# A change to a kernel

A Trainium2 kernel in raw Bass. Each change is traced through the code before it is run; then its result is given, and at the end why.

## The inputs

From the reference program:

~~~python
D_MODEL = 1024
BATCH = 1
SEQ = 1024
DEPTH = 2
CTX_LEN = 256
GRID_W = 64
WIN_HEADS = 8
WIN_KV_HEADS = 2
WIN_GROUP = WIN_HEADS // WIN_KV_HEADS
WIN_HEAD_DIM = 64
WINDOW = 128
BAND_BLOCK = 128
MLA_HEADS = 8
MLA_Q_RANK = 384
MLA_KV_RANK = 256
MLA_NOPE_DIM = 64
MLA_ROPE_DIM = 32
MLA_V_DIM = 64
QUERY_BLOCK = 128
N_EXPERTS = 16
CAPACITY_FACTOR = 2
EXPERT_FF = 1024
ROPE_THETA = 10000.0
LN_EPS = 1e-5
RMS_EPS = 1e-6
NEG_INF = -1e30
ALPHA = (2 * DEPTH) ** 0.25
BETA = (8 * DEPTH) ** -0.25
N_BRANCH = 2
WIN_Q_W = WIN_HEADS * WIN_HEAD_DIM
WIN_KV_W = WIN_KV_HEADS * WIN_HEAD_DIM
MLA_OUT_W = MLA_HEADS * MLA_V_DIM
WIN_SCALE = WIN_HEAD_DIM ** -0.5
MLA_SCALE = (MLA_NOPE_DIM + MLA_ROPE_DIM) ** -0.5
KEY_SIZES = [WIN_KV_W, WIN_KV_W, MLA_KV_RANK, MLA_ROPE_DIM]
QUERY_SIZES = [WIN_Q_W, MLA_Q_RANK, N_BRANCH * D_MODEL]
KEY_COLS = sum(KEY_SIZES)
IN_COLS = KEY_COLS + sum(QUERY_SIZES)
kernel_name = "hybrid_dit_gqa_mla_ecmoe"
_drawn_inputs = setup_inputs
def setup_inputs(seed: int = 0) -> dict:
    key = jax.random.key(seed)
    ks = jax.random.split(key, 24)
    f32 = jnp.float32
    L, D = DEPTH, D_MODEL
    def nrm(k, shape, scale):
        return jax.random.normal(k, shape, f32) * scale
    def gain(k, shape):
        return 1.0 + 0.02 * jax.random.normal(k, shape, f32)
    return {
        "x": nrm(ks[0], (BATCH, SEQ, D), 1.0),
        "c": nrm(ks[1], (BATCH, D), 1.0),
        "ctx": nrm(ks[2], (BATCH, CTX_LEN, D), 1.0),
        "c_ctx": nrm(ks[3], (D,), 1.0),
        "w_ada": nrm(ks[4], (L, D, 6 * D), 0.5 * D ** -0.5),
        "b_ada": nrm(ks[5], (L, 6 * D), 0.02),
        "w_in": nrm(ks[6], (L, D, IN_COLS), D ** -0.5),
        "attn_sink": nrm(ks[7], (L, WIN_HEADS), 0.5),
        "mla_q_norm": gain(ks[8], (L, MLA_Q_RANK)),
        "mla_kv_norm": gain(ks[9], (L, MLA_KV_RANK)),
        "w_uq": nrm(ks[10], (L, MLA_Q_RANK, MLA_HEADS * (MLA_NOPE_DIM + MLA_ROPE_DIM)), MLA_Q_RANK ** -0.5),
        "w_ukv": nrm(ks[11], (L, MLA_KV_RANK, MLA_HEADS * (MLA_NOPE_DIM + MLA_V_DIM)), MLA_KV_RANK ** -0.5),
        "w_oa": nrm(ks[12], (L, WIN_Q_W, D), WIN_Q_W ** -0.5),
        "w_ob": nrm(ks[13], (L, MLA_OUT_W, D), MLA_OUT_W ** -0.5),
        "w_out": nrm(ks[14], (L, D, D), BETA * D ** -0.5),
        "ln1_g": gain(ks[15], (L, D)),
        "ln1_b": nrm(ks[16], (L, D), 0.02),
        "w_router": nrm(ks[17], (L, D, N_EXPERTS), D ** -0.5),
        "w_exp_gate": nrm(ks[18], (L, N_EXPERTS, D, EXPERT_FF), D ** -0.5),
        "w_exp_up": nrm(ks[19], (L, N_EXPERTS, D, EXPERT_FF), D ** -0.5),
        "w_exp_down": nrm(ks[20], (L, N_EXPERTS, EXPERT_FF, D), BETA * EXPERT_FF ** -0.5),
        "ln2_g": gain(ks[21], (L, D)),
        "ln2_b": nrm(ks[22], (L, D), 0.02),
    }
def setup_inputs(seed=0):
    import zlib
    import numpy as np
    out = dict(_drawn_inputs(seed))
    spreads = {}
    factors = {'ctx': 8.0,
     'c_ctx': 4.205,
     'b_ada': 8.0,
     'attn_sink': 64.0,
     'mla_q_norm': 8.0,
     'mla_kv_norm': 8.0,
     'w_uq': 8.0,
     'w_oa': 2.807,
     'w_ob': 2.815}
    for name, (base, spread) in spreads.items():
        noise = np.random.default_rng([zlib.crc32(name.encode()), seed]).standard_normal(out[name].shape)
        drawn = base * np.exp(spread * noise) if base else spread * noise
        out[name] = __import__('jax').numpy.asarray(drawn.astype(out[name].dtype))
    for name, factor in factors.items():
        out[name] = (out[name] * factor).astype(out[name].dtype)
    return out
~~~

## The kernel

This version passes the check below. Parts that the changes do not touch are left out, as marked.

~~~python
from contextlib import ExitStack
import concourse.bass as bass
import numpy as np
from concourse import mybir
F32 = mybir.dt.float32
U32 = mybir.dt.uint32
ALU = mybir.AluOpType
ACT = mybir.ActivationFunctionType
AX = mybir.AxisListType
P = 128
D = 1024
KD = D // P
CTX, SEQ = 256, 1024
TOK = CTX + SEQ
# ... lines 15 to 21 left out
E, FF = 16, 1024
CAP_L, CAP_C = 2 * SEQ // E, 2 * CTX // E
# ... lines 24 to 32 left out
    def __init__(self, sems, before=None):
        self.sems, self.before = sems, before or {}
# ... lines 35 to 38 left out
def layer_counts(tiles, chunks, ctx):
    g = 1 + ctx
    n = dict(wp_in=16, wk_in=2 * 16, wq_in=16, wu_in=2 * 16, tab_in=16, q_in0=(ctx + 4) * 32, q_in1=(ctx + 4) * 32, mk_in0=4 * 16, mk_in1=4 * 32, m_in=64, hT_in0=16, hT_in1=16, hT_in2=16, mw_in0=KD * 40, mw_in1=KD * 40,
             wo_in=16, lnc_in=5 * 16, m5_in=16 * (2 + 4 * ctx), z_in0=16 * (tiles - ctx), z_in1=16 * ctx, gb2_in=32, out_st=16 * tiles)
# ... lines 43 to 58 left out
    n |= {k: 8 * E for k in "au yt".split()} | {k: 9 * E for k in "sil act".split()}
# ... lines 60 to 63 left out
def build(nc, a, out):
    with ExitStack() as ctx:
# ... lines 66 to 71 left out
        x1_d = dram("x_mid", (TOK, D))
        z_d = dram("moe_sum", (TOK, D))
        xs_d = dram("x_next", (TOK, D))
# ... lines 75 to 77 left out
        def at(off, *dims):
            n = int(np.prod(dims))
            assert off + n <= WORDS, (off, dims)
            v = arena[:, off:off + n]
            if len(dims) == 1:
                return v
            names = "abcd"[:len(dims)]
            return v.rearrange(f"p ({' '.join(names)}) -> p {' '.join(names)}", **{c: d for c, d in zip(names, dims)})
# ... lines 86 to 92 left out
        R = 512
# ... lines 94 to 114 left out
        xb = at(R + 16896, D)
# ... lines 116 to 153 left out
        w_o = at(R, KD, D)
        xr = at(O, D)
        zt = at(O + 1024, D)
        xn = at(O + 2048, D)
        x1t = at(O + 3072, D)
# ... lines 159 to 161 left out
        zs = at(O + 6144, D)
        gb1 = at(O + 7168, 2, D)
        m2b = at(O + 20480, 2, D)
# ... lines 165 to 172 left out
        idxf = at(O + 25408, 32)
        cand = at(O + 25440, 64)
        rev = at(O + 25504, P)
        affc = at(O + 25088, TC, E)
        lnc = at(O + 25152, 2 * KD)
        lng = at(O + 25168, 2, 2, KD)
        pick = at(O + 25632, 3, E)
        ctxr = at(O + 26000, 2, CTX)
        valc = at(O + 25728, CAP_C)
        idc8 = at(O + 25760, CAP_C).bitcast(U32)
        idcf = at(O + 25792, CAP_C)
        idxT = at(O + 27904, 2, E).bitcast(U32)
        affS = at(O + 27936, 2, E)
        icur = at(O + 27968, 8).bitcast(U32)
        xg = at(O + 10240, D)
        xgc = at(O + 11264, D)
        xgT = at(O + 12288, KD, 160)
        actT = at(O + 13568, KD, 160)
        m5c = at(O + 27648, 256)
        first_rows = at(O + 27648, P)
        first = at(O + 27776, 2).bitcast(U32)
        affC = affS[:, 1, :]
        idxC = at(O + 27984, E).bitcast(U32)
        colb = at(O + 26770, 2)
        four = at(O + 26512, 2, 4, CAP_C)
        Y = at(O + 16128, D)
        Yc = at(O + 17152, 256)
        silb = at(O + 18176, 2, 160)
        m5h = at(O + 9216, 512)
        TW = at(O, 4, 2, 4, 256)
        SA = at(O + 8192, 4, 4, 64)
        UU = at(O + 14848, 4, 256)
        pk2 = at(O + 28000, 2, E)
        idx2 = at(O + 28032, 2, E).bitcast(U32)
        aff2 = at(O + 28064, 2, E)
        hcol = at(O + 28096, 2)
        ring = at(R, RING, KD, 256)
        z2 = at(O + 19584, 2, D)
# ... lines 211 to 216 stand in the diff
        pairs2 = at(O + 26752, 2, P)
        idxo = at(O + 28098, 2, 2).bitcast(U32)
        zsum, zneg, zsq, zroot, zrs, znm = (at(O + 9728 + 8 * i, SEQ // P) for i in range(6))
        fbn = at(O + 9776, 4, 6)
        fst = at(O + 9800, 4, 2)
        fcp = at(O + 9808, 2, 4, 2)
# ... lines 223 to 229 stand in the diff
        CH = [[(0, 256), (256, 512), (768, 512)], [(256, 512), (768, 512)]]
        NCH = [len(c) for c in CH]
        NG, NS = [8, 7], [7, 6]
        NN = [CAP_L + CAP_C, CAP_L]
        def sems(names):
            return {n: ctx.enter_context(nc.semaphore(n)) for n in names}
        G = Sems(sems("id_in const_in cond_in cT bT silc big0 big1 big2 big3 warm adS adR adA ada_in0 ada_in1 ada pr fz rowc mod_st0 mod_st1 modr_in modT modT_cp mod1 bars".split()))
        counts = layer_counts(TT, NCH[0], 1)
        own = sems(counts)
        L = [Sems(own), Sems(own, counts)]
        block = ctx.enter_context(nc.Block())
        def x_rows(l, t):
            if l:
                return xs_d[ds(t * P, P), :]
            if isinstance(t, int) and t < TC:
                return a["ctx"][0, t * P:(t + 1) * P, :]
            return a["x"][0, ds((t - TC) * P, P), :]
        def tiles(eng, body, first=0):
            for t in range(first, TC):
                body(t, t, False)
            with eng.Fori(TC, TT - 1) as t:
                body(t, t, False)
            body(TT - 1, TT - 1, True)
        def kind(t):
            return 1 if isinstance(t, int) and t < TC else 0
        def mod_bc(l, v, part):
            r = (v * 6 + part) * KD
            return mod_d[l, r:r + KD, :].rearrange("(o k) p -> o (k p)", o=1).to_broadcast([P, D])
        def led_pairs(l, eng, lead, body):
            lead(0, None if l == 0 else 0)
            if l == 0:
                body(0, 0, None, 0)
            for i in range(3):
                body(i + 1 - l, TC + i * 2, i, i + 1)
            body(4 - l, TC + 6, 3, None)
        def of(l, lp, ctx, full):
            return 0 if lp is None else ctx * (1 - l) + full * lp
        def after(lp, n, lp_next):
            if n < 7:
                return lp, n + 1
            return (lp_next, 8) if lp_next is not None else None
# ... lines 271 to 280 left out
        def tr_count(l, lp, n, part, ci):
            full = lp is not None
            return of(l, lp, 24, 72) + n % 8 * (9 if full else 3) + "AWB".index(part) * (3 if full else 1) + ci + 1
        def pa_count(l, lp, n, k):
            return of(l, lp, 24, 48) + n % 8 * (6 if lp is not None else 3) + k
# ... lines 286 to 289 left out
        def last_copy(lp):
            return 6 if lp is not None else 3
        def sM_count(l, lp, n, part, ci):
            full = lp is not None
# ... lines 294 to 312 left out
        def ending(l, e):
            return e - (E - 2) if l == DEPTH - 1 and isinstance(e, int) and e >= E - 2 else None
        def group(b):
            return range(EARLY, SEQ // P) if b else range(EARLY)
        @block.sync
        def _(sp):
# ... lines 319 to 323 left out
            ld(brow[0:2 * KD, :], a["b_ada"][0, 0:2 * D].rearrange("(k p) -> k p", p=P), G["cond_in"])
            ld(xb, x_rows(0, 0), L[0]["x_in"])
            for i in range(4):
                ld(adA[:, i], a["w_ada"][0].rearrange("(k p) n -> p k n", p=P)[:, :, i * 512:(i + 1) * 512], G[f"big{i}"])
# ... lines 328 to 353 left out
            for l in range(DEPTH):
                s = L[l]
                for free, dst, src, sem in proj_weights(l):
                    if l:
                        sp.wait_ge(*L[l - 1]("au", 8 * (E - 1) + free))
# ... lines 359 to 363 left out
                def keep_x(t):
                    sp.wait_ge(*L[0]("g2", t + 1))
                    ld(xs_d[ds(t * P, P), :], xb, L[0]["out_st"])
# ... lines 367 to 396 left out
                if l:
                    sp.wait_ge(*L[0]("out_st", 16 * TT))
# ... lines 399 to 423 left out
                def weights(i, then=None):
                    for u in range(2):
# ... lines 426 to 428 left out
                        wg = w[:, :, C_G:C_G + 2 * D].rearrange("p k (g n) -> p k g n", g=2)
# ... lines 430 to 477 left out
                ld(gb1[:, 0, :], a["ln1_g"][l:l + 1, :].to_broadcast([P, D]), s["lnc_in"])
                ld(gb1[:, 1, :], a["ln1_b"][l:l + 1, :].to_broadcast([P, D]), s["lnc_in"])
# ... lines 480 to 530 left out
                    next_ada(9, 11, 0)
                    for c in range(9, 10):
                        ada_store(1, c, 1 - c % 2)
                    sp.wait_ge(*s("gat", 32))
                    for c in (2, 3):
                        ring_load(0, c)
                    sp.wait_ge(G["ada"], 8 + 11)
                    for c in (6, 7):
                        ring_load(0, c)
                    for c in range(10, 12):
                        ada_store(1, c, 1 - c % 2)
                    for c in (8, 9):
                        ring_load(0, c)
                    sp.wait_ge(G["mod_st0"], 4 * 32 + 9 * 32)
                    sp.wait_ge(G["mod_st1"], 4 * 32 + 3 * 32)
                    ld(mrow[0:96, :], mod_d[1], G["modr_in"])
                    ring_load(0, 11)
                    sp.wait_ge(*s("sel_cp", 1))
                    tables(1)
                else:
                    step1(TC, TC, False, ahead_loads)
                    with sp.Fori(TC + 1, TT - 1) as t:
                        step1(t, t, False)
                    step1(TT - 1, TT - 1, True)
                    sp.wait_ge(*s("y", NT[l]))
                    for c in range(RING):
                        if c not in ahead:
                            ring_load(0, c)
                def experts(e):
                    for c in range(RING):
                        if c < 8:
                            sp.wait_ge(*s("au", (e - 1) * 8 + (c // 2) * 2 + 2))
                        else:
                            sp.wait_ge(*s("yt", (e - 1) * 8 + 4))
                        ring_load(e, c)
                with sp.Fori(1, E) as e:
                    experts(e)
                if l < DEPTH - 1:
                    continue
# ... lines 570 to 582 stand in the diff
        @block.tensor
        def _(pe):
            def mms(o, pairs_, start=True, stop=True):
                n = len(pairs_)
                for i, (lt, rh) in enumerate(pairs_):
                    m = pe.matmul(o, lt, rh, start=start and i == 0, stop=stop and i == n - 1)
                return m
            def tr(o, i):
                return pe.transpose(o, i, ident)
            pe.wait_ge(G["id_in"], 16)
            pe.wait_ge(G["cond_in"], 48)
            pe.matmul(PS[:, 7, 0:16], crow[0:16, :], ident[0:16, 0:16], start=True, stop=True).then_inc(G["cT"], 1)
            pe.matmul(PS[:, 3, 0:16], brow[0:16, :], ident[0:16, 0:16], start=True, stop=True).then_inc(G["bT"], 1)
            def ada_strips(o, w, b=None):
                for k in range(KD):
                    for j in range(4):
                        m = pe.matmul(o[j * 32:(j + 1) * 32, :], silp[:, k, :], w[:, k, j * P:(j + 1) * P], start=k == 0, stop=b is None and k == KD - 1)
                if b is None:
                    m.then_inc(G["adS"], 1)
                    return
                for j in range(4):
                    m = pe.matmul(o[j * 32:(j + 1) * 32, :], onesr[0:1, :], b[0:1, j * P:(j + 1) * P], start=False, stop=True)
                m.then_inc(G["ada"], 1)
            for l in range(DEPTH):
                s = L[l]
                def x_transposes(t):
                    if l:
                        pe.wait_ge(*L[0]("g2", t + 1))
                    else:
                        pe.wait_ge(*s("x_in", (t + 1) * 16))
                    for c in range(2):
                        for k in range(4):
                            m = tr(PS[:, 4 + c, k * P:(k + 1) * P], xb[:, (c * 4 + k) * P:(c * 4 + k + 1) * P])
                        m.then_inc(s["xT"], 1)
                x_transposes(0)
                if l == 0:
                    pe.wait_ge(G["silc"], 2)
                    def columns(c):
                        pe.wait_ge(G["adR"], c + 1)
                        return tr(PS[:, 7, c * P:(c + 1) * P], adt[:, c, :])
                    for c in range(4):
                        pe.wait_ge(G[f"big{c}"], 16)
# ... lines 625 to 691 left out
                def scores(p, lp, n, part):
                    u, c, N = n // 4 % 2, n % 4, p * 8 + n
                    full = lp is not None
# ... lines 695 to 733 left out
                def transposes(p, lp, n, part, prev=None):
                    N = p * 8 + n
                    full = lp is not None
# ... lines 737 to 759 left out
                def outputs(p, lp, n):
                    u, c, N = n // 4, n % 4, p * 8 + n
                    full = lp is not None
# ... lines 763 to 1000 left out
                def expert(e, last):
# ... lines 1002 to 1004 left out
                    for f in range(KD):
# ... lines 1006 to 1018 left out
                        m.then_inc(s["au"], 1)
# ... lines 1020 to 1076 left out
        def _(act):
# ... lines 1078 to 1084 left out
            for l in range(DEPTH):
                s = L[l]
                def h_half(t, sem_val=None):
# ... lines 1088 to 1092 left out
                    for k in range(4):
                        m = A(hts[:, k, :], PS[:, 4, k * P:(k + 1) * P], ACT.Identity,
                              scale=modT[:, l, v, 1, k:k + 1], bias=modT[:, l, v, 0, k:k + 1])
                    m.then_inc(s["h_a"], 1)
                def norm_x(t):
                    q = L[0]
                    act.wait_ge(*q("st2", t + 1))
                    A(stat[:, 24:25], stat[:, 27:28], ACT.Sqrt, bias=epsc[:, 0:1]).then_inc(q["sq2"], 1)
                    act.wait_ge(*q("rs2", t + 1))
                    A(o2[:, 0, :], z2[:, 1 if isinstance(t, int) and t == 1 else 0, :], ACT.Identity, scale=stat[:, 12:13], bias=stat[:, 13:14]).then_inc(q["n2"], 1)
# ... lines 1103 to 1108 left out
                def step(t, n, last):
# ... lines 1110 to 1117 left out
                    A(stat[:, 2:3], stat[:, 0:1], ACT.Sqrt, scale=1.0 / KVR, bias=epsc[:, 1:2])
                    A(stat[:, 3:4], stat[:, 1:2], ACT.Sqrt, scale=1.0 / QR, bias=epsc[:, 1:2]).then_inc(s["rms"], 1)
# ... lines 1120 to 1146 left out
                def expo(p, lp, n, part):
                    N, st, b = p * 8 + n, stat_at(n), score_set(part, n)
                    full = lp is not None
                    if part == "W":
                        nk = 640 if full else CTX
                        for g in range(2):
                            act.wait_ge(*s("mxW", 2 * N + 1 + g))
                            A(PW[:, g * nk:(g + 1) * nk], PW[:, g * nk:(g + 1) * nk], ACT.Exp, bias=stat[:, st["negW"] + g:st["negW"] + g + 1],
# ... lines 1155 to 1161 left out
                    A(PM[:, g, 0:nk], flat(b)[:, 0:nk], ACT.Exp, bias=stat[:, st["negM"] + g:st["negM"] + g + 1],
                      accum_out=stat[:, st["sums"] + 2 + g:st["sums"] + 3 + g]).then_inc(s["pM"], 1)
                def copy_chunks(p, lp, n, part):
                    full = lp is not None
# ... lines 1166 to 1195 left out
                if l:
                    act.wait_ge(*L[0]("out_st", 16 * TT))
# ... lines 1198 to 1224 left out
                def ln_a(t, last=False):
# ... lines 1226 to 1229 left out
                    A(stat[:, 7:8], stat[:, 9:10], ACT.Sqrt, bias=epsc[:, 0:1]).then_inc(s["lnr"], 1)
                    act.wait_ge(*s("lnb", n + 1))
                    A(xn, zt, ACT.Identity, scale=stat[:, 10:11], bias=stat[:, 11:12]).then_inc(s["lnn"], 1)
# ... lines 1233 to 1242 left out
                def tr_a(t):
# ... lines 1244 to 1248 left out
                    for k in range(4):
                        m = A(h2t[:, k, :], PS[:, 2, k * P:(k + 1) * P], ACT.Identity,
                              scale=lng[:, v, 0, k:k + 1], bias=lng[:, v, 1, k:k + 1])
# ... lines 1252 to 1294 left out
                    ada_rows(7, 0, 6, 5)
                    ada_rows(8, 1, 1, 6)
                    ada_rows(9, 0, 7, 0)
                act.wait_ge(*s("sel", 2 - l))
                A(cand, PS[:, 2, 0:64], ACT.Copy).then_inc(s["sel_up"], 1)
                if l == 0:
                    ada_rows(10, 1, 2, 1)
                    ada_rows(11, 0, 8, 0)
                N = NN[l]
                def rows_a(e):
                    act.wait_ge(*s("xgT", 2 * e + 1))
                    if not (isinstance(e, int) and e == 0):
                        act.wait_ge(*s("au", e * 8))
                    for k in range(4):
                        m = A(xgT[:, k, 0:P], PS[:, 0, k * P:(k + 1) * P], ACT.Identity,
                              scale=modT[:, l, 0, 4, k:k + 1], bias=modT[:, l, 0, 3, k:k + 1])
                    if l == 0:
                        act.wait_ge(*s("xgT", 2 * e + 2))
                        for k in range(KD):
                            m = A(xgT[:, k, P:N], PS[:, 2, k * 32:(k + 1) * 32], ACT.Identity,
                                  scale=modT[:, l, 1, 4, k:k + 1], bias=modT[:, l, 1, 3, k:k + 1])
                    m.then_inc(s["xa"], 1)
                def moments_a(n):
                    act.wait_ge(G[f"big{n % EARLY}"], 32 if n < EARLY else 48)
                    A(zjunk, z_tile(n), ACT.Copy, accum_out=zsum[:, n:n + 1])
                    act.drain()
                    A(zneg[:, n:n + 1], zsum[:, n:n + 1], ACT.Copy, scale=-1.0 / D)
                    act.drain()
                    A(zjunk, z_tile(n), ACT.Square, bias=zneg[:, n:n + 1], accum_out=zsq[:, n:n + 1])
                    act.drain()
                def roots_a(b):
                    r = slice(group(b)[0], group(b)[-1] + 1)
                    A(zroot[:, r], zsq[:, r], ACT.Sqrt, scale=1.0 / D, bias=epsc[:, 0:1]).then_inc(s["sq2"], 1)
                def scaled_a(n):
                    act.wait_ge(*s("rs2", 1 if n < EARLY else 3))
                    A(z_tile(n), z_tile(n), ACT.Identity, scale=zrs[:, n:n + 1], bias=znm[:, n:n + 1]).then_inc(s["n2"], 1)
                def row_roots(slot, n):
                    act.wait_ge(*s("rs2", slot + 2))
                    A(froot[:, slot:slot + n], fvar[:, slot:slot + n], ACT.Sqrt, bias=epsc[:, 0:1]).then_inc(s["sq2"], 1)
# ... lines 1334 to 1340 stand in the diff
                        act.wait_ge(*s("au", e * 8 + f + 1))
# ... lines 1342 to 1364 stand in the diff
                        row_roots(3, 1)
                    if last and l == 0:
                        A(stat[:, 25:26], epsc[:, 0:1], ACT.Sqrt)
                rows_a(0)
                with_first(act, expert, 1 + l)
        @block.vector
        def _(dve):
            def TTR(o, x, y, op):
                return dve.tensor_tensor(o, x, y, op)
            dve.memset(onesr, 1.0)
            dve.memset(silp.rearrange("p k c -> p (k c)"), 0.0).then_inc(G["silc"], 1)
            dve.memset(epsc[:, 0:1], LN_EPS)
            dve.memset(epsc[:, 1:2], RMS_EPS).then_inc(G["bars"], 1)
            dve.wait_ge(G["bT"], 1)
            dve.tensor_copy(bcol[:, 0:KD], PS[:, 3, 0:KD])
            dve.tensor_scalar(bcol[:, KD:], PS[:, 3, KD:2 * KD], 1.0, None, ALU.add)
            dve.drain()
            dve.wait_ge(G["adA"], 1)
            for v in range(2):
                m = TTR(modT[:, 0, v, 0:2, :].rearrange("p a b -> p (a b)"), PS[:, 7, :].rearrange("p (j r) -> p j r", r=32)[:, :, v], bcol, ALU.add)
            m.then_inc(G["mod1"], 1)
            dve.drain()
            def ada_scales(l, parts, signal=True):
                dve.wait_ge(G["modT_cp"], l + 1)
                for v in range(2):
                    for part in parts:
                        m = dve.tensor_scalar(modT[:, l, v, part, :], modT[:, l, v, part, :], 1.0, None, ALU.add)
                if signal:
                    m.then_inc(G["mod1"], 1)
            def norm_x(t):
                q = L[0]
                b = 1 if isinstance(t, int) and t == 1 else 0
                if b:
                    dve.wait_ge(*q("z_in1", 16))
                else:
                    dve.wait_ge(*q("z_in0", 16 if isinstance(t, int) and t == 0 else t * 16))
                for h in range(2):
                    dve.bn_stats(stat[:, 32 + 6 * h:38 + 6 * h], z2[:, b, h * 512:(h + 1) * 512])
                dve.drain()
# ... lines 1404 to 1411 left out
                if not (isinstance(t, int) and t == 0):
                    dve.wait_ge(*L[1]("xT", 2 * t))
                    dve.wait_ge(*q("out_st", 16 * t))
# ... lines 1415 to 1430 left out
            for l in range(DEPTH):
# ... lines 1432 to 1496 left out
                def maxima(p, lp, n, part, between):
                    st, b, g = stat_at(n), score_set(part, n), "AB".index(part)
                    neg = stat[:, st["negM"] + g:st["negM"] + g + 1]
                    if lp is None:
# ... lines 1501 to 1511 left out
                def copy_chunk(p, lp, n, part):
                    if lp is None:
# ... lines 1514 to 1518 left out
                def masked(p, lp, n, prev=None):
                    u, c, N = n // 4 % 2, n % 4, p * 8 + n
                    st, b = stat_at(n), score_set("W", n)
                    full = lp is not None
# ... lines 1523 to 1526 left out
                    if prev:
                        dve.wait_ge(*s("tr", tr_count(l, *prev, "W", len(chunks("W", prev[0] is not None)) - 1)))
# ... lines 1529 to 1576 left out
                if l:
                    dve.wait_ge(*L[0]("out_st", 16 * TT))
# ... lines 1579 to 1804 left out
                def rows_d(e):
                    dve.wait_ge(*s("xgT", 2 * e + 2))
                    if not (isinstance(e, int) and e == 0):
                        dve.wait_ge(*s("au", e * 8))
# ... lines 1809 to 1858 left out
                def roots_d(b):
                    r = slice(group(b)[0], group(b)[-1] + 1)
                    dve.wait_ge(*s("sq2", b + 1))
                    dve.reciprocal(zrs[:, r], zroot[:, r])
                    dve.drain()
                    TTR(znm[:, r], zneg[:, r], zrs[:, r], ALU.mult).then_inc(s["rs2"], 1)
                def gain(n):
                    dve.wait_ge(*s("n2", n + 1))
                    TTR(z_tile(n), z_tile(n), gb2[:, 0, :], ALU.mult).then_inc(s["gm"], 1)
# ... lines 1868 to 1878 left out
                    dve.drain()
                    TTR(fvar[:, r], fcp[:, 0, r, 1], fsq[:, r], ALU.add).then_inc(s["rs2"], 1)
                def row_centred(i, r):
                    dve.scalar_tensor_tensor(out=zrow[i][:, r, :], in0=zrow[i][:, r, :], scalar=fcp[:, 0, 2 * i + r, 0:1], in1=gbh[:, 0, :],
                                             op0=ALU.subtract, op1=ALU.mult)
                def row_scales(slot, n):
                    dve.wait_ge(*s("sq2", 2 + max(slot, 1)))
                    dve.reciprocal(frs[:, slot:slot + n], froot[:, slot:slot + n])
                    dve.drain()
                def row_scaled(i, r):
                    slot = 2 * i + r
                    dve.scalar_tensor_tensor(out=zrow[i][:, r, :], in0=zrow[i][:, r, :], scalar=frs[:, slot:slot + 1], in1=gbh[:, 1, :],
                                             op0=ALU.mult, op1=ALU.add).then_inc(G["fz"], 1)
                def rows_out(e, last):
                    b = ending(l, e)
                    def scaled_rows(r):
                        m = dve.scalar_tensor_tensor(out=Y[:, r * 512:(r + 1) * 512], in0=Y[:, r * 512:(r + 1) * 512], scalar=aff2[:, r, ds(e, 1)],
                                                     in1=m5h, op0=ALU.mult, op1=ALU.mult)
                        if b != 1:
                            m.then_inc(s["ylat"], 1)
                            return
                        dve.drain()
                        TTR(zrow[1][:, r, :], zrow[1][:, r, :], Y[:, r * 512:(r + 1) * 512], ALU.add)
                        dve.drain()
                        row_moments(1, r).then_inc(s["st2"], 1)
                    if not (isinstance(e, int) and e == 0):
                        dve.wait_ge(*s("sc", e * 32))
                        if l == 0:
                            dve.wait_ge(*s("scc", e * 16))
                    stage(e, 2, "stage_s")
                    if l == 0:
                        dve.wait_ge(*s("yt", 8 * e + 1))
                        dve.scalar_tensor_tensor(out=Yc, in0=PS[:, 7, 0:256], scalar=affC[:, ds(e, 1)], in1=m5c,
                                                 op0=ALU.mult, op1=ALU.mult).then_inc(s["yctx"], 1)
                    dve.wait_ge(*s("yt", 8 * e + 2))
                    dve.wait_ge(*s("sil", (e + 1) * 9))
                    TTR(Y[:, 0:256], UU[:, 0, :], PS[:, 5, 256:512], ALU.add)
                    if b == 1:
# ... lines 1917 to 1930 stand in the diff
                    dve.drain()
# ... lines 1932 to 1939 stand in the diff
                    dve.wait_ge(*s("yt", 8 * e + 8))
                    TTR(UU[:, 3, :], UU[:, 1, :], PS[:, 2, 0:256], ALU.add)
                    dve.drain()
                    TTR(Y[:, 768:1024], UU[:, 3, :], PS[:, 7, 256:512], ALU.add)
                    TTR(Y[:, 512:768], UU[:, 3, :], PS[:, 2, 256:512], ALU.subtract)
# ... lines 1945 to 1952 stand in the diff
                            dve.drain()
                            row_centred(1, r)
                        for r in range(2):
                            row_scales(2 + r, 1)
                            row_scaled(1, r)
                def expert(e, last):
                    if not last:
                        dve.wait_ge(*s("gat", (e + 1) * 16 * (2 - l)))
                        stage(e + 1, 0, "stage_g")
# ... lines 1962 to 1967 stand in the diff
                            token_sums(f == 7)
                        if f == 6 and ending(l, e) == 1:
                            dve.wait_ge(*s("z_in0", 64))
                            row_moments(0, 0)
                            row_moments(0, 1).then_inc(s["st2"], 1)
                    if not last:
                        rows_d(e + 1)
                    if ending(l, e) == 1:
                        row_variances(0, 2, 0)
                        dve.drain()
                        for r in range(2):
# ... lines 1979 to 1986 stand in the diff
                stage(0, 0, "stage_g")
                halves()
                rows_d(0)
                with_first(dve, expert, 1 + l)
        @block.gpsimd
        def _(pool):
            pool.memset(first, 0)
            pool.drain()
            pool.nop(nofuse=True)
            pool.indirect_dma_start(out=first_rows[0:CAP_C, :], out_offset=None, in_=a["ident"],
                                    in_offset=bass.IndirectOffsetOnAxis(ap=first[0:CAP_C, 0:1], axis=0)).then_inc(G["warm"], 16)
            for l in range(DEPTH):
                s = L[l]
                tl = TL[l][0]
                pool.wait_ge(*s("kT_cp", 2 * TT))
                pool.wait_ge(*s("qM_cp", 2 * TT))
                pool.wait_ge(*s("qW_cp", TT))
                pool.wait_ge(*s("ka_cp", TT))
                for u in range(2):
                    pool.tensor_copy(kwm[:, u, 0:CTX], kaT[:, 0:CTX])
                pool.drain()
                def near_keys(lp, u):
                    b = lp * 2 + u + 1
                    pool.tensor_copy(kwm[:, u, CTX:512], kaT[:, ds(b * P, 2 * P)]).then_inc(s["kw"], 1)
                    pool.tensor_copy(kwf[:, u, :], kaT[:, ds((b + 2) * P, P)]).then_inc(s["kw"], 1)
                    pool.tensor_copy(vw[:, u], va[:, ds(b, 3), :]).then_inc(s["kw"], 1)
                for u in range(2):
                    near_keys(0, u)
                with pool.Fori(1, 4) as lp:
                    for u in range(2):
                        pool.wait_ge(*s("pv", (lp - l) * 8 + 4 * u + 4))
                        near_keys(lp, u)
                def take(t):
                    n = t - tl
                    if isinstance(n, int) and n == 0:
                        for c in range(2):
                            pool.wait_ge(*s("mrg", 7 * NCH[l] + (c if l else 1)))
                            pool.tensor_copy(mst1[:, c * 4:c * 4 + 4, :], mrgT[:, c * 4:c * 4 + 4, t * P:(t + 1) * P]).then_inc(s["mst"], 1)
# ... lines 2025 to 2032 left out
                take(tl + 1)
                with pool.Fori(tl + 2, TT) as t:
                    take(t)
                pool.wait_ge(*s("x1_st", 16 * NT[l]))
                pool.wait_ge(*s("z_st", 16 * NT[l]))
                pool.wait_ge(*s("y", NT[l]))
                def gather(e):
                    pool.wait_ge(*s("stage_g", e + 1))
                    if not (isinstance(e, int) and e == 0):
                        pool.wait_ge(*s("xgT", 2 * e))
                    pool.nop(nofuse=True)
                    pool.indirect_dma_start(out=xg, out_offset=None, in_=x1_d,
                                            in_offset=bass.IndirectOffsetOnAxis(ap=icur[:, 0:1], axis=0)).then_inc(s["gat"], 16)
                    if l == 0:
                        pool.nop(nofuse=True)
                        pool.indirect_dma_start(out=xgc[0:CAP_C, :], out_offset=None, in_=x1_d,
                                                in_offset=bass.IndirectOffsetOnAxis(ap=icur[0:CAP_C, 1:2], axis=0)).then_inc(s["gat"], 16)
                def scatter(e, last=False):
                    pool.wait_ge(*s("stage_s", e + 1))
                    if not (isinstance(e, int) and e == 0):
                        pool.wait_ge(*s("sc", e * 32))
                    if l == 0:
                        pool.wait_ge(*s("yctx", e + 1))
                        if not (isinstance(e, int) and e == 0):
                            pool.wait_ge(*s("scc", e * 16))
                        pool.nop(nofuse=True)
                        pool.indirect_dma_start(out=z_d.rearrange("t (j n) -> (t j) n", j=4), out_offset=bass.IndirectOffsetOnAxis(ap=icur[:, 3:4], axis=0),
                                                in_=Yc, in_offset=None, compute_op=ALU.add).then_inc(s["scc"], 16)
                    if l == 0 and last:
                        pool.wait_ge(*s("scc", 16 * E))
                        pool.dma_start(z2[:, 0, :], z_d[0:P, :]).then_inc(s["z_in0"], 16)
                        pool.dma_start(z2[:, 1, :], z_d[P:2 * P, :]).then_inc(s["z_in1"], 16)
                    for r in range(2):
                        pool.wait_ge(*s("ylat", 2 * e + r + 1))
                        pool.nop(nofuse=True)
                        pool.indirect_dma_start(out=z_d.rearrange("t (j n) -> (t j) n", j=2), out_offset=bass.IndirectOffsetOnAxis(ap=icur[:, 4 + r:5 + r], axis=0),
                                                in_=Y[:, r * 512:(r + 1) * 512], in_offset=None, compute_op=ALU.add).then_inc(s["sc"], 16)
                def bias(n):
                    pool.wait_ge(*s("gm", n + 1))
# ... lines 2072 to 2078 stand in the diff
                            pool.indirect_dma_start(out=zrow[i][:, r, :], out_offset=None, in_=z_d.rearrange("t (j n) -> (t j) n", j=2),
                                                    in_offset=bass.IndirectOffsetOnAxis(ap=idx2[:, r, E - 2 + i:E - 1 + i], axis=0)).then_inc(s["z_in0"], 16)
                def final_rows():
                    pool.wait_ge(*s("out_st", 16 * NT[l]))
                    for i in range(2):
                        if i:
                            pool.wait_ge(*s("scc", 32))
                        for r in range(2):
                            pool.wait_ge(G["fz"], 2 * i + r + 1)
                            pool.nop(nofuse=True)
                            pool.indirect_dma_start(out=out.rearrange("b t (j n) -> (b t j) n", j=2), out_offset=bass.IndirectOffsetOnAxis(ap=idxo[:, r, i:i + 1], axis=0),
                                                    in_=zrow[i][:, r, :], in_offset=None).then_inc(s["scc"], 16)
                def expert(e, last):
                    if not last:
# ... lines 2093 to 2106 stand in the diff
                pool.dma_start(gb2[:, 1, :], a["ln2_b"][l:l + 1, :].to_broadcast([P, D])).then_inc(s["gb2_in"], 16)
                if l:
                    for g in range(2):
                        for i, name in enumerate(("ln2_g", "ln2_b")):
                            pool.dma_start(gbh[g * 64:(g + 1) * 64, i, :], a[name][l:l + 1, g * 512:(g + 1) * 512].to_broadcast([64, 512])).then_inc(s["gb2_in"], 16)
                with_first(pool, expert, 1 + l)
                if l == 0:
                    scatter(E - 1, True)
                else:
                    final_rows()
                if l == 0:
                    pool.wait_ge(*s("sc", 32 * E))
                    with pool.Fori(TC, TT) as t:
                        pool.wait_ge(*s("n2", t))
                        pool.dma_start(z2[:, 0, :], z_d[ds(t * P, P), :]).then_inc(s["z_in0"], 16)
_INS = ["x", "c", "ctx", "c_ctx", "w_ada", "b_ada", "w_in", "attn_sink", "mla_q_norm", "mla_kv_norm", "w_uq", "w_ukv",
        "w_oa", "w_ob", "w_out", "ln1_g", "ln1_b", "w_router", "w_exp_gate", "w_exp_up", "w_exp_down", "ln2_g", "ln2_b"]
def _tables():
    n = np.arange(SEQ)
    pos = np.stack([n // GRID_W, n % GRID_W], 1).astype(np.float32)
    cols = []
    for dim in (WD, ROPE):
        nf = dim // 4
        inv = np.power(np.float32(THETA), -np.arange(nf, dtype=np.float32) / np.float32(nf)).astype(np.float32)
        ang = pos[:, :, None] * inv
        c, s = np.cos(ang), np.sin(ang)
        cols.append(np.stack([c, c], 2).reshape(SEQ, dim))
        cols.append(np.stack([-s, s], 2).reshape(SEQ, dim))
    lat = np.concatenate(cols, 1)
    still = np.concatenate([np.ones((CTX, WD)), np.zeros((CTX, WD)), np.ones((CTX, ROPE)), np.zeros((CTX, ROPE))], 1)
    rope = np.concatenate([still, lat], 0).astype(np.float32)
    i, j = np.arange(P)[:, None], np.arange(P)[None, :]
    off = NEG / WSCALE
    prev = np.where(j >= i, 0.0, off)
    nxt = np.where(j <= i, 0.0, off)
    z = np.zeros((P, P))
    mask = np.concatenate([z, z, prev, z, nxt], 1).astype(np.float32)
    full = np.full((P, P), off)
    edge = np.stack([np.stack([full, prev, prev, prev]), np.stack([nxt, nxt, nxt, full])]).astype(np.float32)
    return {"ident": np.eye(P, dtype=np.float32), "rope": rope, "wmask": mask, "edge": edge}
def kernel(**inputs):
# ... lines 2148 to 2158 left out
    out = nc.dram_tensor("out_0", (1, SEQ, D), F32, kind="ExternalOutput").ap()
# ... lines 2160 to 2162 left out
~~~

## The check

Each version is built for the chip and then run in the instruction-level simulator with its race detector on. The run must end, and the outputs must be finite and agree with the reference within bounds. A version can fail by a data race, a semaphore race, a deadlock, NaN or inf, wrong values, a read of memory that it has not written, or a refusal by the build. The simulator fills memory that was never written with NaN and refuses most reads of bytes that still belong to an earlier tile.

## Change 1, to the kernel above

~~~diff
--- before.py
+++ after.py
@@ -211,6 +211,7 @@
         o2 = at(O + 21632, 2, D)
         gb2 = at(O + 23680, 2, D)
         zq = at(O + 19584, 4, D)
+        zb = at(R, 4, D)
         zrow = at(O + 11264, 2, 512), at(O + 17152, 2, 512)
         zjunk = at(O + 18496, D)
         gbh = at(O + 25728, 2, 512)
@@ -223,7 +224,7 @@
         fsq, fvar, froot, frs = (at(O + 9824 + 4 * i, 4) for i in range(4))
         EARLY = 4
         def z_tile(n):
-            return zq[:, n % EARLY, :]
+            return zq[:, n, :] if n < EARLY else zb[:, n - EARLY, :]
         TL = [list(range(TT)), list(range(TC, TT))]
         NT = [len(t) for t in TL]
         NPAIR = [n // 2 for n in NT]
@@ -570,13 +571,11 @@
                 def out_rows(n):
                     sp.wait_ge(*s("g2", n + 1))
                     ld(out[0, n * P:(n + 1) * P, :], z_tile(n), s["out_st"])
-                for n in group(0):
-                    out_rows(n)
+                sp.wait_ge(*s("au", 8 * (E - 1) + 2))
                 sp.wait_ge(*s("sc", 32 * (E - 1)))
-                sp.wait_ge(*s("out_st", 16 * EARLY))
                 for n in group(1):
                     ld(z_tile(n), z_d[(TC + n) * P:(TC + n + 1) * P, :], G[f"big{n % EARLY}"])
-                for n in group(1):
+                for n in range(SEQ // P):
                     out_rows(n)
                 sp.wait_ge(*s("out_st", 16 * NT[l]))
                 sp.wait_ge(*s("scc", 64))
@@ -1334,7 +1333,7 @@
                 def expert(e, last):
                     b = ending(l, e)
                     for f in range(KD):
-                        if b == 0 and f == 3:
+                        if b == 0 and f == 5:
                             act.wait_ge(*s("sc", 32 * (E - 2)))
                             for n in group(0):
                                 act.dma_start(z_tile(n), z_d[(TC + n) * P:(TC + n + 1) * P, :]).then_inc(G[f"big{n}"], 16)
@@ -1342,23 +1341,32 @@
                         if not (isinstance(e, int) and e == 0 and f < 2):
                             act.wait_ge(*s("act", e * 9 + f - 1))
                         A(silb[:, f % 2, 0:N], PS[:, 3 + f % 2, 0:N], ACT.Silu).then_inc(s["sil"], 1)
-                        if b is not None and f >= 4:
-                            moments_a(group(b)[f - 4])
+                        if b == 0 and f >= 6:
+                            moments_a(f - 6)
+                        if b == 1 and f < 4:
+                            scaled_a(f)
+                        if b == 1 and f >= 4:
+                            moments_a(f)
                     if l == 0 and isinstance(e, int) and e == 0:
                         act.wait_ge(G["modT"], 2)
                         A(modT[:, 1].rearrange("p v a b -> p (v a b)"), PS[:, 7, 0:96], ACT.Copy).then_inc(G["modT_cp"], 1)
-                    if b is not None:
-                        roots_a(b)
+                    if b == 1:
+                        roots_a(1)
                     if not last:
                         rows_a(e + 1)
                     elif l:
                         row_roots(0, 2)
-                    if b is not None:
-                        scaled_a(group(b)[0])
+                    if b == 0:
+                        moments_a(2)
+                    if b == 1:
+                        scaled_a(group(1)[0])
                     act.wait_ge(*s("yt", 8 * e + 2))
                     A(UU[:, 0, :], PS[:, 5, 0:256], ACT.Copy).then_inc(s["sil"], 1)
-                    if b is not None:
-                        for n in group(b)[1:]:
+                    if b == 0:
+                        moments_a(3)
+                        roots_a(0)
+                    if b == 1:
+                        for n in group(1)[1:]:
                             scaled_a(n)
                     if last and l:
                         row_roots(2, 1)
@@ -1917,14 +1925,13 @@
                         row_scales(0, 2)
                         for r in range(2):
                             row_scaled(0, r)
-                    if b is not None:
+                    if b == 1:
                         gain(group(b)[0])
-                    if b == 1:
                         gain(group(b)[1])
                     dve.wait_ge(*s("yt", 8 * e + 4))
                     TTR(UU[:, 1, :], UU[:, 0, :], PS[:, 6, 0:256], ALU.add)
-                    if b is not None:
-                        gain(group(b)[1 + b])
+                    if b == 1:
+                        gain(group(b)[2])
                     dve.drain()
                     dve.wait_ge(*s("yt", 8 * e + 6))
                     TTR(UU[:, 2, :], UU[:, 1, :], PS[:, 7, 256:512], ALU.add)
@@ -1932,8 +1939,8 @@
                     TTR(Y[:, 256:512], UU[:, 2, :], PS[:, 6, 256:512], ALU.add)
                     dve.drain()
                     scaled_rows(0)
-                    if b is not None:
-                        gain(group(b)[2 + b])
+                    if b == 1:
+                        gain(group(b)[3])
                     if last and l == 0:
                         dve.wait_ge(*s("gb2_in", 32))
                         norm_x(0)
@@ -1945,8 +1952,7 @@
                     dve.drain()
                     scaled_rows(1)
                     if b == 0:
-                        for n in group(b)[3:]:
-                            gain(n)
+                        roots_d(0)
                     if b == 1:
                         for r in range(2):
                             row_variances(2 + r, 1, 1 + 2 * r)
@@ -1962,6 +1968,8 @@
                     for f in range(KD):
                         dve.wait_ge(*s("sil", e * 9 + f + 1))
                         TTR(actT[:, f, 0:N], silb[:, f % 2, 0:N], PS[:, 3 + f % 2, N:2 * N], ALU.mult).then_inc(s["act"], 1)
+                        if ending(l, e) == 1 and 1 <= f < 5:
+                            gain(f - 1)
                         if 2 <= f < 6:
                             weight_sums(e, f - 2)
                         if f > 5:
@@ -1979,8 +1987,8 @@
                             row_centred(0, r)
                     if ending(l, e) == 0:
                         dve.wait_ge(*s("gb2_in", 96))
-                    if ending(l, e) is not None:
-                        roots_d(ending(l, e))
+                    if ending(l, e) == 1:
+                        roots_d(1)
                     if l == 0 and isinstance(e, int) and e == 0:
                         ada_scales(1, (1, 4))
                     rows_out(e, last)
@@ -2072,7 +2080,6 @@
                     pool.tensor_tensor(z_tile(n), z_tile(n), gb2[:, 1, :], ALU.add).then_inc(s["g2"], 1)
                 def own_rows():
                     pool.wait_ge(*s("sc", 32 * (E - 1)))
-                    pool.wait_ge(*s("out_st", 16 * EARLY))
                     for i in range(2):
                         for r in range(2):
                             pool.nop(nofuse=True)
@@ -2093,14 +2100,9 @@
                         gather(e + 1)
                     if not (isinstance(e, int) and e == 0):
                         scatter(e - 1)
-                    if ending(l, e) == 0:
-                        for n in group(0)[:3]:
-                            bias(n)
                     if ending(l, e) == 1:
-                        for n in group(0)[3:]:
-                            bias(n)
                         own_rows()
-                        for n in group(1):
+                        for n in range(SEQ // P):
                             bias(n)
                 gather(0)
                 pool.dma_start(gb2[:, 0, :], a["ln2_g"][l:l + 1, :].to_broadcast([P, D])).then_inc(s["gb2_in"], 16)
~~~

### Trace

1. The diff, hunk by hunk.
 - `zb = at(R, 4, D)`: a new view over the weight ring, words 512 to 4608.
 - `z_tile(n)`: tiles 0-3 stay in `zq`, tiles 4-7 move to `zb`.
 - sync tail: the early output stores and the `out_st` 64 wait go. A wait `au` 8*(E-1)+2 comes in, and all eight stores follow the four loads on `big0..3`.
 - act: the four loads of group 0 move from f == 3 to f == 5 of expert 14. Moments 0,1 run at f = 6,7, moment 2 after `rows_a`, moment 3 after the `UU` copy. `roots_a(0)` follows, and `scaled_a(0..3)` moves to expert 15.
 - vector: the gains of group 0 move to expert 15, f = 1..4. `roots_d(0)` moves behind `scaled_rows(1)` of expert 14.
 - gpsimd: `own_rows` loses its `out_st` wait, and all biases come in expert 15.

2. Does `zb` hit live weights? A ring slot is KD*256 = 2048 words, so `zb` covers slots 0 and 1 exactly. The reload rule for c = 0,1 is `au` (e-1)*8+2, the point where those slots are free. For expert 15 that gives 8*15+2 = 122, the value sync now waits for. No later weights are loaded into the ring. This closes.

3. Are the tiles in `zq` overwritten too early? Group 1 no longer lands in `zq`, so the dropped `out_st` 64 wait guarded a reuse that is gone. For `own_rows`, the targets are `zrow` at O+11264..12288 and O+17152..18176, which `zq` (O+19584 on) does not touch. In layer 1, `xgc` and `Yc` are unused by the printed gather and scatter. `final_rows` still waits `out_st` 16*8 = 128, so its writes of `out` follow all the stores. This closes.

4. Do the counts of `sq2`, `rs2`, `n2` and `gm` still agree?
 - `roots_a(0)` makes `sq2` 1 at the end of expert 14, and `roots_d(0)` waits 1 and makes `rs2` 1.
 - In expert 15, `row_variances(0, 2, 0)` makes `rs2` 2, then `roots_d(1)` waits `sq2` 2 and makes `rs2` 3, the value `scaled_a(4)` needs.
 - `row_roots(0, 2)` waits `rs2` 2 and follows `roots_a(1)`, so `sq2` keeps its order.
 - `scaled_a` runs 0..3, then 4, then 5..7. `gain(n)` waits n+1 and runs 0..3 at f = 1..4, then 4,5,6,7. `bias(n)` waits n+1.
 These agree.

5. Can the new order lock? In expert 15, act at f = 0 makes `sil` 136, then waits `rs2` 1, which vector made at the end of expert 14 from `sq2` 1. Act had already issued that root. Vector at f = 1 waits `sil` 137, issued after `scaled_a(0)`, so `gain(0)` finds `n2` 1. At f = 4 act waits `act` 138, which vector makes at f = 2, and `gain(1)` after it needs only `n2` 2 from f = 1. `moments_a(4)` needs `big0` 48, from sync after `au` 122 and `sc` 480. Scatter 14 is issued by gpsimd without any bias before it. No cycle appears.

6. The removed early order needs a list. What held scatter 14 behind the group 0 loads of `z_d`? The load is `act.dma_start(z_tile(n), z_d[(TC + n) * P:...])` after `sc` 32*14 = 448. It reads tokens without expert 14's contribution. Scatter 14 is an accumulate over `z_d` through row indices and may write any latent row. It must therefore wait until all four reads have completed.
 - Before: `moments_a(0..3)` ran at f = 4,5,6,7, each waiting `big{n}` 32. The `UU` copy came later and made `sil` 9*15 = 135. Vector waits `sil` (e+1)*9 = 135 before it builds `Y`, then makes `ylat` 29 and 30, for which `scatter` waits. All four reads were finished.
 - After: moments 0 and 1 run at f = 6,7, and moment 2 before the copy, so `big0`, `big1` and `big2` at 32 precede `sil` 135. `moments_a(3)` is printed after `A(UU[:, 0, :], ...).then_inc(s["sil"], 1)`. Nothing before `sil` 135 on act waits for `big3`.

7. Does another path order the read of tile 3? Gpsimd in `expert(15)` goes straight to `scatter(14)`, which waits `stage_s` 15, `sc` 448, `ylat` 29 and `ylat` 30.
 - `stage_s` 15 is vector's `stage(e, 2, ...)`, early in `rows_out`.
 - `ylat` 29 and 30 come from `scaled_rows(0)` and `scaled_rows(1)`, which need `yt` values of expert 14 and `sil` 135.
 - `roots_d(0)`, which waits `sq2` 1 and so `moments_a(3)`, comes after `scaled_rows(1)` on vector. It does not gate `ylat` 30.
 - The load itself is issued on act before `sil` 135, but issue is not completion. The Trainium skill's DMA page says that nothing orders DMAs across engines or queues except the completion semaphore, and it warns specifically about an accumulating DMA beside another access of the same bytes. `big3` at 32 is that completion, and it is unread here.
 The read of `z_d` tile 3 (tokens 640..767) and the accumulate of expert 14 are unordered. That is a data race on DRAM, even though expert 14's rows are later replaced from `zrow`.

8. The other user of `big3`. Sync issues the load of tile 7 on `big3` after `au` 122 and `sc` 480. Act's `moments_a(3)` waits `big3` 32, when it has 16 from `adA` and 16 pending from tile 3. The path to `sc` 480 is the one in step 7 and does not contain `big3` 32. For `au` 122, the first two f steps of expert 15 use banks 3 and 4, last read in expert 14 before the copy. The PE waits in `expert` are left out, so whether a stronger wait sits there is not decided. On the printed lines, tile 7's increments could help to meet the wait for tile 3. It is a second fault, met after scatter 14 has finished.

9. `big0..2`: each 32 wait precedes `sil` 135, hence precedes `sc` 480 and the second loads. These close. For group 1, sync reads `z_d` after `sc` 480, and layer 1 issues no scatter 15, since `final_rows` takes its place. This closes too.

10. Weighing. Memory, counts and deadlock close. The remaining faults come from moving `moments_a(3)` behind the `sil` increment: first the unordered read of tile 3 against scatter 14's accumulate, then the mixed increments on `big3`. In real time the load probably ends before the scatter, so values would likely be right. A detector working by semaphore order should still report the DRAM pair first. The forecast is a data race; what could spare it is a detector that does not see an indirect accumulate against this read.

Verdict before the run: it fails with a data race (chance of passing: 23 in 100).

### Result

The version failed with a data race.

~~~text
RaceCondition: Single-core race (core 0)
WRITE(moe_sum) without proper synchronization with prior op READ(moe_sum) that updates big3 to 32, but this WRITE only waited on big3 >= 16. Both are SDMA packets (numbered per (queue, engine) ring, over the whole run, in the order their producers registered them): prior is packets on HWDGE queue of Activation (qActDynamicHW) engines 0,1,2,3,4,5,6,7,8,9,10,11,12,13,14,15 (#3 on engine 0); current is packet #143 on SWDGE queue 0 (qPoolDynamic) engine 0: different DMA queues, and nothing but a waited semaphore orders packets across queues. Remedy: wait the earlier DMA's semaphore before issuing  [cut]
Prior Instruction I-15990 : ACT DMACopy out=[dt.float32@arena_set+47744:[[53200, 128], [1, 1024]]] in=[dt.float32@moe_sum_set+655360:[[1024, 128], [1, 1024]]] queue=qActDynamicHW mode=Copy oob_is_err=True cce_op=AluOpType.bypass single_packet=False ant_dge_precooked=True  update:S[big3]+=16
Current Instruction I-22484 :  PL DMACopy out=[dt.float32@moe_sum_set:[[512, 2560], [1, 512]]] in=[dt.float32@arena_set+41216:[[53200, 128], [1, 512]], dt.uint32@arena_set+53060:[[53200, 128], [1, 1]], R[Pool_last_index_22482]] queue=qPoolDynamic mode=Copy oob_is_err=True cce_op=AluOpType.add single_packet=False ant_dge_precooked=False  update:S[sc]+=16
~~~

## Trying a fix

Steps 6 and 7 found this. `big3` to 32 is the tile 3 read, I-15990: source offset 655360 is token 640. I-22484 is scatter 14's accumulate, covered only to 16. A wait on gpsimd before `scatter(e - 1)` supplies the completion and leaves `moments_a(3)` behind the copy.

~~~diff
--- before.py
+++ after.py
@@ -2100,4 +2100,6 @@
                         gather(e + 1)
                     if not (isinstance(e, int) and e == 0):
+                        if ending(l, e) == 1:
+                            pool.wait_ge(G["big3"], 32)
                         scatter(e - 1)
                     if ending(l, e) == 1:
~~~

Scatter 14 then follows all four reads: `big0..2` through `sil` 135, `big3` directly. Tile 7's load waits `sc` 480, so its increment follows the 32 that `moments_a(3)` counts, which closes step 8 too. No cycle appears: the tile 3 load needs only `sc` 448, from scatter 13. No count changes. The remaining risk is a second fault in `zb` or the moved gains that this race hid; a pass is likely. Chance of passing: 83 in 100.

The patched version passed the check.

The run confirms that the added wait ends the race and that no other fault shows in the simulator. It cures the fault, and both halves of `scatter(14)` stand behind it. "needs only `sc` 448" is too narrow: the load also follows act's waits for f 0 to 4. Only scatter 14's freedom to start during the read is given up. Act could wait before the `UU` copy instead.

## Why change 1 failed

The deciding rule comes from the Trainium skill's DMA page: only a waited completion semaphore orders DMAs on different queues. Before the change, `moments_a(3)` at f = 7 took that wait ahead of the `UU` copy, and the scatter inherited it.

A chip could really overlap the two. By the printed code, though, the read changes nothing in `z_d`, and expert 14's rows of `out` are rewritten by `final_rows` after all the stores. To this pair only the checker likely objects. The `big3` fault of step 8, unless a left-out wait excludes it, would let a chip use tile 3 before all of it has landed. The filling of `idx2` and `idxo` is left out, and no chip run is shown.

The trace in hindsight. The forecast was right. Step 6 decided it, and step 7 excluded the other paths. These values of the trace hold on a recount: `au` 122, `sil` 135, `ylat` 29 and 30, `sc` 448 and 480, tokens 640 to 767. Step 10's doubt whether the detector sees an indirect accumulate against this read is settled: it does.

Step 8 left the PE waits open, since they are not printed, and no run reported its `big3` fault. The patched version does not have it: Pool's wait for 32 precedes `scatter(14)`, hence `sc` 480 and tile 7's load. An increment ordered after those that a wait counted is safe for that wait. Step 10's remark on real time is a guess.

To carry over. When a consumer's wait on a DMA semaphore is moved past another increment, check whether that increment carried the load's completion to a later write of the bytes that it reads or to a later access of the bytes that it fills, and do this for each tile separately.
